# A change to a kernel

A Trainium2 kernel in Tile for eight cores. Each change is traced through the code before it is run; then its result is given, and at the end why.

## The inputs

From the reference program:

~~~python
D_MODEL = 1024
BATCH = 1
SEQ = 512
DEPTH = 2
GRID_W = 64
D_FF = 2816
N_AB = (DEPTH + 1) // 2
N_C = DEPTH // 2
D_POOL = D_MODEL // 2
POOL_WINDOWS = (2, 4, 8, 16)
N_POOL_GROUPS = len(POOL_WINDOWS)
POOL_GROUP = D_POOL // N_POOL_GROUPS
D_SSM = D_MODEL - D_POOL
SSM_GROUP = 16
N_SSM_GROUPS = D_SSM // SSM_GROUP
SSM_STATE = 64
N_HEADS = 16
HEAD_DIM = D_MODEL // N_HEADS
D_ATTN = N_HEADS * HEAD_DIM
MAX_KH = 8
KW = 16
RMS_EPS = 1e-6
DT_MIN = 1e-3
DT_MAX = 1e-1
A_RE_MAX = -1e-4
kernel_name = 'hybrid_pool_s5_natten_macaron'
F32 = jnp.float32
_first_inputs = setup_float32
_narrow_inputs = setup_float32
~~~

The reference program's inputs, by name, type and shape, before any split over the cores:

~~~text
x: bfloat16 [1, 512, 1024]
norm_g: bfloat16 [2, 6, 1024]
ffn_w_gate: bfloat16 [2, 2, 1024, 2816]
ffn_w_up: bfloat16 [2, 2, 1024, 2816]
ffn_w_down: bfloat16 [2, 2, 2816, 1024]
ab_w_in: bfloat16 [1, 1024, 1024]
pool_w: bfloat16 [1, 4, 128, 128]
pool_scale: bfloat16 [1, 512]
ssm_A_re: bfloat16 [1, 2, 32, 64]
ssm_A_im: bfloat16 [1, 2, 32, 64]
ssm_log_dt: bfloat16 [1, 2, 32]
ssm_B_re: bfloat16 [1, 2, 32, 64, 16]
ssm_B_im: bfloat16 [1, 2, 32, 64, 16]
ssm_C_re: bfloat16 [1, 2, 32, 16, 64]
ssm_C_im: bfloat16 [1, 2, 32, 16, 64]
ssm_D: bfloat16 [1, 512]
ssm_w_glu: bfloat16 [1, 512, 512]
ssm_b_glu: bfloat16 [1, 512]
ab_w_out: bfloat16 [1, 1024, 1024]
na_w_qkv: bfloat16 [1, 1024, 3072]
na_rpb: bfloat16 [1, 16, 15, 31]
na_w_out: bfloat16 [1, 1024, 1024]
~~~

## The kernel

This version passes the check below. Parts that the changes do not touch are left out, as marked.

~~~python
import math
import ml_dtypes
import numpy as np
import concourse.bass as bass
from concourse import mybir
BF = mybir.dt.bfloat16
F32 = mybir.dt.float32
I32 = mybir.dt.int32
ALU = mybir.AluOpType
ACTF = mybir.ActivationFunctionType
AX = mybir.AxisListType
RG = [list(range(8))]
EPS = 1e-6
D = 1024
FF = 352
KT = [(0, 128), (128, 128), (256, 96)]
BLOCKS = [(0, [0, 1]), (1, [0, 1, 2]), (2, [1, 2, 3]), (3, [2, 3])]
TWO_PI_HI = 6.28125
TWO_PI_LO = 2.0 * math.pi - 6.28125
_8 = ("core_a", "core_b", "hbm")
def input_shard_spec():
    return {
# ... lines 23 to 38 left out
def _consts():
# ... lines 40 to 42 left out
    for b, ws in BLOCKS:
        for w in ws:
            m = np.zeros((8, 16, 8, 16), np.float32)
            for c_ in range(16):
                c = 16 * b + c_
                cs = min(max(c - 8, 0), 48)
                for k_ in range(16):
                    kc = 16 * w + k_
                    if not (cs <= kc < cs + 16):
                        m[:, c_, :, k_] = -1e30
            masks.append(m.reshape(128, 128)[::-1])
# ... lines 54 to 68 left out
def kernel(tc, ins, outs):
    nc = tc.nc
    V, S, G, T = nc.vector, nc.scalar, nc.gpsimd, nc.tensor
# ... lines 72 to 77 left out
    with ExitStack() as es:
        W = es.enter_context(tc.sbuf_pool(name="wts", bufs=1))
        P1 = es.enter_context(tc.sbuf_pool(name="per", bufs=1))
        WK = es.enter_context(tc.sbuf_pool(name="wk", bufs=2))
        PS = es.enter_context(tc.psum_pool(name="ps", bufs=1))
        def ps_gu(dt=F32, shape=None):
            return PS.tile(shape or [128, 512], dt, name="gu", tag="gu", bufs=3)
        def ps_dn(dt=F32, shape=None):
            return PS.tile(shape or [128, 512], dt, name="dn", tag="dn", bufs=3)
        def ps_mx(dt=F32, shape=None):
            return PS.tile(shape or [128, 512], dt, name="mx", tag="mx", bufs=2)
        def warm(n, w=512, ps=None):
            b = ps or ps_dn()
            for i in range(n):
                T.matmul(b[:, 0:w], ones[:], busy[:, 0:w], start=True, stop=True)
        dma = nc.sync.dma_start
        flow, gate = [], [None]
        SYNC = mybir.DependencyInfo(mybir.DependencyClass.Sync, mybir.DependencyReason.DATA)
        def bulk(**kw):
            d = nc.sync.dma_start(**kw)
            if gate[0]:
                tc.add_manual_dep(d.ins, gate[0].ins.name, SYNC, reason="load pacing")
                gate[0] = None
            if len(flow) >= 2:
                tc.add_manual_dep(d.ins, flow[-2].ins.name, SYNC, reason="load pacing")
            flow.append(d)
# ... lines 104 to 106 left out
        xa = P1.tile([64, 1024], BF, name="xa", tag="s_G1")
        dma(out=xa[:], in_=ins["x"][0])
        sm = P1.tile([128, 320], BF, name="sm")
        nc.scalar.dma_start(out=sm[:], in_=small_d[:])
        ident, rev, iota = sm[:, 0:128], sm[:, 128:256], sm[:, 256:320]
        gn = P1.tile([96, 128], BF, name="gn")
        dma(out=gn[:], in_=ins["norm_g"][:].rearrange("l i (k p) -> (l i k) p", p=128))
        ones = P1.tile([128, 128], BF, name="ones")
        V.memset(ones[:], 1.0)
        busy = P1.tile([128, 512], BF, name="busy")
        G.memset(busy[:], 1.0)
        half = P1.tile([128, 64], BF, name="half")
        V.memset(half[:], 0.5)
        ecst = P1.tile([128, 32], F32, name="ecst")
        V.memset(ecst[:], D * EPS)
        ebc = P1.tile([1, 2, 32], BF, name="ebc")
        EB = [ebc, ebc]
        def eps_bf(e, o):
            G.tensor_copy(o[:, 0], e)
            G.tensor_tensor(o[:, 1], e, o[:, 0], ALU.subtract)
        eps_bf(ecst[0:1], ebc)
        mhalf = P1.tile([128, 1], F32, name="mhalf")
        G.memset(mhalf[:], -0.5)
        pr = P1.tile([32, 128], BF, name="pr")
        V.memset(pr[:], 0.0)
        zz = P1.tile([2, 512], BF, name="zz")
        V.memset(zz[:], 0.0)
        ldt_b = P1.tile([128, 8], BF, name="ldt_b")
        def load_rows():
            for j, nm in ((0, "ssm_A_re"), (8, "ssm_A_im")):
                for hh in range(2):
                    nc.sync.dma_start(out=pr[j:j + 8, 64 * hh:64 * hh + 64], in_=ins[nm][0].rearrange("d g p -> (d g) p"))
            nc.sync.dma_start(out=ldt_b[:], in_=ins["ssm_log_dt"][0].rearrange("d g -> (d g)").partition_broadcast(128))
        wg, wu, wd = [], [], []
        def load_ffn(n, dma=bulk, dma2=None):
            l, i = n // 2, n % 2
            g = W.tile([128, 8, FF], BF, name=f"wg{n}", tag=f"wg{n % 3}")
            u = W.tile([128, 8, FF], BF, name=f"wu{n}", tag=f"wu{n % 3}")
            d = W.tile([128, 3, D], BF, name=f"wd{n}", tag=f"wd{n % 3}")
            gs = ins["ffn_w_gate"][l, i].rearrange("(k p) f -> p k f", p=128)
            us = ins["ffn_w_up"][l, i].rearrange("(k p) f -> p k f", p=128)
            def chunk(k0, k1, dma2=None):
                dma(out=g[:, k0:k1], in_=gs[:, k0:k1])
                (dma2 or dma)(out=u[:, k0:k1], in_=us[:, k0:k1])
            def down(after=None):
                ds_ = ins["ffn_w_down"][l, i]
                xs = [dma(out=d[:, k], in_=ds_[k * 128:k * 128 + 128]) for k in range(2)]
                xs.append(dma(out=d[0:96, 2], in_=ds_[256:352]))
                for x in xs if after else ():
                    tc.add_manual_dep(x.ins, after.ins.name, SYNC, reason="load pacing")
            for k in range(0, 4 if dma2 else 8, 2):
                chunk(k, k + 2, dma2)
            def rest(after):
                x = nc.sync.dma_start(out=g[:, 4:8], in_=gs[:, 4:8])
                tc.add_manual_dep(x.ins, after.ins.name, SYNC, reason="load pacing")
                dma(out=u[:, 4:8], in_=us[:, 4:8])
# ... lines 163 to 169 left out
        bst = P1.tile([128, 8, 16], BF, name="bst")
        cn1 = P1.tile([128, 128], BF, name="cn1")
        pr2 = P1.tile([32, 128], BF, name="pr2")
        V.memset(pr2[:], 0.0)
        brow = P1.tile([128, 512], BF, name="brow")
        wip = W.tile([128, 8, 128], BF, name="wip")
        wz = W.tile([128, 8, 128], BF, name="wz")
        wgr = W.tile([128, 64], BF, name="wgr")
        band = W.tile([128, 4, 512], BF, name="band")
# ... lines 179 to 192 left out
        def load_mix0():
            wgl = W.tile([128, 8, 512], BF, name="wgl")
            for r0 in (0, 4):
                bulk(out=wgl[64:128, r0:r0 + 4], in_=ins["ssm_w_glu"][0][r0 * 64:r0 * 64 + 256].rearrange("(r p) n -> p r n", p=64))
            wo0 = W.tile([128, 8, D], BF, name="wo0")
            for r0 in range(0, 8, 2):
                for hh in range(2):
                    o = 512 * hh + r0 * 64
                    bulk(out=wo0[64 * hh:64 * hh + 64, r0:r0 + 2], in_=ins["ab_w_out"][0][o:o + 128].rearrange("(r p) n -> p r n", p=64))
            ld.update(wgl=wgl, wo0=wo0)
        def load_rpb():
            scr = nc.dram_tensor("rpb_scr", [2, 512], BF)
            dma(out=scr[:], in_=zz[:])
            dma(out=scr[:, 16:481], in_=ins["na_rpb"][0].rearrange("h a b -> h (a b)"))
            Tt = [P1.tile([128, 8, 48], BF, name=f"a_T{hh}") for hh in range(2)]
            for hh in range(2):
                base = scr[:]
                for r in range(8):
                    src = bass.AP(base.tensor, base.offset + hh * 512 + r * 31, [[1, 16], [31, 8], [1, 48]])
                    dma(out=Tt[hh][16 * r:16 * r + 16], in_=src)
            ld.update(Tt=Tt)
        def load_mask():
            mask = W.tile([128, 1280], BF, name="mask", tag="wip")
            bulk(out=mask[:], in_=mask_d[:])
            ld.update(mask=mask)
        def load_attn():
            wqkv = W.tile([128, 8, 3, 128], BF, name="wqkv", tag="wgl")
            for j in range(3):
                bulk(out=wqkv[:, :, j], in_=ins["na_w_qkv"][0][:, bass.ds(pid * 128 + 1024 * j, 128)].rearrange("(k p) f -> p k f", p=128))
            ld.update(wqkv=wqkv)
        def load_wo1():
            wo1 = W.tile([128, 8, D], BF, name="wo1")
            for r0 in range(0, 8):
                bulk(out=wo1[:, r0], in_=ins["na_w_out"][0][r0 * 128:r0 * 128 + 128])
            ld.update(wo1=wo1)
        gT = P1.tile([128, 96], F32, name="gT")
        gG = P1.tile([128, 88], F32, name="gG")
        h, AG_, RV, E2, HG = [None] * 2, [None] * 2, [None] * 2, [None] * 2, [None] * 2
        def gb(l, i, src=None):
            c0 = (l * 6 + i) * 8
            return (src or gT)[:, c0:c0 + 8].unsqueeze(2).to_broadcast([128, 8, 32])
        def wk(shape, dt, nm, bufs=2):
            return WK.tile(shape, dt, name=nm, tag=nm, bufs=bufs)
        def bro(y):
            return y[:].unsqueeze(1).to_broadcast([128, 8, 32])
# ... lines 238 to 250 left out
        def sumsq(sq, ss, e=None):
            if e is not None:
                for j in range(2):
                    T.matmul(ss, ones[0:1], e[0:1, j], start=(j == 0), stop=False)
            for k in range(8):
                T.matmul(ss, ones[:], sq[:, k, :], start=(k == 0 and e is None), stop=(k == 7))
            return ss
        def gather(a, src):
            out = WK.tile([128, 8, 8, 32], BF, name="ag", tag=f"ag{a}", bufs=1)
            o3 = out[:].rearrange("p r k t -> p r (k t)")
            with tc.collective(replica_groups=RG, shared_outs=[o3], sems=1, stream=("g", a)) as cc:
                (sem,) = cc.sems
                inc = cc.remote_dma_broadcast_einops(o3, src[:].rearrange("p k t -> p (k t)"), remote_sem=sem, repeat="R p f -> S p R f")
                cc.wait_inc(sem, inc, acquire=[o3])
            AG_[a] = out
            last_trigger[0] = cc.last_trigger
        def gather_r(a, src):
            out = WK.tile([128, 8, 32], F32, name="rv", tag=f"rv{a}", bufs=1)
            with tc.collective(replica_groups=RG, shared_outs=[out[:]], sems=1, stream=("r", a)) as cc:
                (sem,) = cc.sems
                inc = cc.remote_dma_broadcast_einops(out[:], src, remote_sem=sem, repeat="R p f -> S p R f")
                cc.wait_inc(sem, inc, acquire=[out[:]])
            RV[a] = out
            last_r[0] = cc.last_trigger
        def all_to_all(send, out, stream):
            with tc.collective(replica_groups=RG, shared_outs=[out], sems=1, stream=stream) as cc:
                (sem,) = cc.sems
                inc = cc.remote_dma_broadcast_einops(out, send, remote_sem=sem, rearrange="R p S f -> S p R f")
                cc.wait_inc(sem, inc, acquire=[out])
            last_trigger[0] = cc.last_trigger
        class Chain:
            fast = False
            def __init__(self, a, l, i, nl=None, ni=None, bank=None):
                self.bank = bank
                self.a, self.l, self.i, self.nl, self.ni = a, l, i, nl, ni
                self.e = ecst
                self.f = []
                self.sq = wk([128, 8, 32], BF, "sq", 3)
                self.tG = wk([128, 8, 32], F32, "tG")
                self.tB = wk([128, 8, 32], F32, "tB")
            def take(self, f, k0=0, k1=8):
                ks = slice(k0, k1)
                S.activation(self.sq[:, ks], f, ACTF.Square)
                self.f.append((ks, f))
                if self.ni is not None:
                    V.tensor_tensor(self.tB[:, ks], f, gb(self.l, self.i, gG)[:, ks], ALU.mult)
            def one(self):
                self.sum()
                self.one_a1()
                self.one_a2()
                self.one_b()
            def sum(self):
                eb = None
                if self.fast:
                    eb = EB[self.a] if self.e is not ecst else ebc
                self.ss = sumsq(self.sq, self.bank[:, 256:288], eb)
            def one_a1(self):
                x = self.ss
                if not self.fast:
                    x = wk([128, 32], F32, "xx", 4)
                    V.tensor_tensor(x[:], self.ss, self.e[:], ALU.add)
                self.r = bro(rsq(x))
            def one_a2(self):
                a, r = self.a, self.r
                V.tensor_tensor(self.tB[:], self.tB[:], r, ALU.mult)
                hg = WK.tile([128, 8, 32], BF, name="hn", tag=f"hn{a}", bufs=2)
                self.hg = V.tensor_tensor(hg[:], HG[a][:], self.tB[:], ALU.add)
                gather(a, hg)
            def one_b1(self):
                a = self.a
                for ks, f in self.f:
                    V.tensor_tensor(self.tG[:, ks], f, gb(self.l, self.i)[:, ks], ALU.mult)
                V.tensor_tensor(self.tG[:], self.tG[:], self.r, ALU.mult)
                V.tensor_tensor(h[a][:], h[a][:], self.tG[:], ALU.add)
            def one_b(self):
                self.one_b1()
                self.square()
            def square(self):
                self.sq2 = wk([128, 8, 32], BF, "sq", 3)
                S.activation(self.sq2[:], h[self.a][:], ACTF.Square)
            def two(self):
                a = self.a
                ss = sumsq(self.sq2, self.bank[:, 288:320], ebc if self.fast else None)
                if not self.fast:
                    x = wk([128, 32], F32, "xx", 4)
                    V.tensor_scalar(x[:], ss, D * EPS, None, ALU.add)
                    ss = x[:]
                gather_r(a, rsq(ss)[:])
                E2[a] = wk([128, 32], F32, f"e2{a}")
                V.tensor_scalar(E2[a][:], ss, 144.0 * EPS, None, ALU.mult)
                EB[a] = wk([1, 2, 32], BF, f"eb{a}")
                eps_bf(E2[a][0:1], EB[a])
                n = self.nl * 6 + self.ni + 2
                if n < 12:
                    HG[a] = WK.tile([128, 8, 32], F32, name="hgf", tag=f"hgf{a}", bufs=1)
                    V.tensor_tensor(HG[a][:], h[a][:], gb(0, n), ALU.mult)
        def two64(sq2, ss, n):
# ... lines 348 to 353 left out
            for a in range(2):
# ... lines 355 to 358 left out
                if n < 12:
                    HG[a] = WK.tile([128, 8, 32], F32, name="hgf", tag=f"hgf{a}", bufs=1)
                    V.tensor_tensor(HG[a][:], h[a][:], gb(0, n), ALU.mult)
        class Ffn:
            def __init__(self, n, a):
                self.n, self.a = n, a
                self.act = WK.tile([128, 3, 256], BF, name="act", tag=f"act{a}", bufs=1)
                self.rec = []
                self.ag = AG_[a]
            def gu_k_outer(self):
                gs = [ps_gu() for _ in KT]
                for ks in (range(0, 4), range(4, 8)):
                    order = [(k, kt) for k in ks for kt in range(3)]
                    if ks[0]:
                        order = [(k, kt) for kt in range(3) for k in ks]
                    for k, kt in order:
                        f0, fn = KT[kt]
                        for j, w in enumerate((wg[self.n], wu[self.n])):
                            T.matmul(gs[kt][0:fn, j * 256:(j + 1) * 256], w[:, k, f0:f0 + fn], self.ag[:, :, k, :], start=(k == 0 and j == 0), stop=(k == 7 and j == 1))
                for kt in range(3):
                    self.glu(kt, gs[kt])
            def gu(self, kt):
                g = self.gu_mm(kt, 0)
                self.gu_mm(kt, 1, g)
                self.glu(kt, g)
            def gu_mm(self, kt, j, gu=None):
                n, ag = self.n, self.ag
                f0, fn = KT[kt]
                gu = gu or ps_gu()
                w = (wg[n], wu[n])[j]
                for k in range(8):
                    T.matmul(gu[0:fn, j * 256:(j + 1) * 256], w[:, k, f0:f0 + fn], ag[:, :, k, :], start=(k == 0), stop=(k == 7))
                return gu
            def glu(self, kt, gu):
                self.glu_a(kt, gu)
                self.glu_b(kt, gu)
            def glu_a(self, kt, gu):
                f0, fn = KT[kt]
                gr = wk([128, 256], BF, "gr", 2)
                V.tensor_tensor(gr[0:fn], gu[0:fn, 0:256], RV[self.a][0:fn].rearrange("p r t -> p (r t)"), ALU.mult)
                self.sg = wk([128, 256], BF, "sg", 2)
                S.activation(self.sg[0:fn], gr[0:fn], ACTF.Silu)
            def glu_b(self, kt, gu):
                f0, fn = KT[kt]
                V.tensor_tensor(self.act[0:fn, kt], self.sg[0:fn], gu[0:fn, 256:512], ALU.mult)
            def dn_mm(self, bank, q, kts):
                for kt in kts:
                    f0, fn = KT[kt]
                    for e in range(2):
                        dt = 2 * q + e
                        T.matmul(bank[:, e * 256:(e + 1) * 256], wd[self.n][0:fn, kt, dt * 128:(dt + 1) * 128], self.act[0:fn, kt], start=(kt == 0 and e == 0), stop=(kt == 2 and e == 1))
            def dn_out(self, bank, q):
                p, o = q // 2, 2 * (q % 2)
                if o == 0:
                    self.send = WK.tile([128, 8, 4, 32], BF, name="send", tag=f"send{p}", bufs=1)
                src = bank[:].rearrange("p (e s t) -> p e s t", e=2, s=8)
                dst = self.send[:, :, o:o + 2, :].rearrange("p s e t -> p e s t")
                self.sent = S.activation(dst, src, ACTF.Copy)
                if o:
                    rec = WK.tile([128, 8, 128], BF, name="rec", tag=f"rec{self.a}{p}", bufs=1)
                    all_to_all(self.send[:].rearrange("p s k t -> p s (k t)"), rec[:], ("a", self.a, p))
                    self.rec.append(rec)
            def dn(self, mid=lambda: None):
                bs = [ps_dn() for _ in range(3)]
                for q in range(3):
                    self.dn_mm(bs[q], q, (0, 1))
                for q in range(3):
                    self.dn_mm(bs[q], q, (2,))
                    self.dn_out(bs[q], q)
                mid()
                b3 = ps_dn()
                self.dn_mm(b3, 3, (0, 1, 2))
                self.dn_out(b3, 3)
            def chain(self, l, i, nl=None, ni=None):
                self.c = Chain(self.a, l, i, nl, ni)
                self.c.e = E2[self.a]
                return self.c
# ... lines 436 to 450 left out
        def ssm_pre():
            prp = ps_mx(BF, [128, 32])
            T.transpose(prp[:], pr[:], ident[0:32, 0:32])
            prT = P1.tile([128, 32], F32, name="prT")
            V.tensor_copy(prT[:], prp[:])
            are_b, aim_b = prT[:, 0:8], prT[:, 8:16]
            iof = P1.tile([128, 64], F32, name="iof")
            V.tensor_copy(iof[:], iota)
            yield
            def t8(nm):
                return P1.tile([128, 8], F32, name=nm)
            def TT(*args):
                G.tensor_tensor(*args)
            def TS(*args):
                G.tensor_scalar(*args)
            dt_, ar, th, are = t8("s_dt"), t8("s_ar"), t8("s_th"), t8("s_are")
            S.activation(dt_[:], ldt_b[:], ACTF.Exp)
            mk = P1.tile([128, 9, 8], F32, name="s_mk")
            ak = P1.tile([128, 2, 72], F32, name="s_ak")
# ... lines 470 to 475 left out
            def wrap(x, shape, parts, TT=TT, TS=TS):
                n = P1.tile(shape, I32, name="wn", tag="wn%d" % shape[-1])
                m = P1.tile(shape, F32, name="wm", tag="r2" if shape[-1] == 512 else "wm%d" % shape[-1])
                TS(n[:], x, 1.0 / (2 * math.pi), None, ALU.mult)
                for c in parts:
                    TS(m[:], n[:], c, None, ALU.mult)
                    TT(x, x, m[:], ALU.subtract)
# ... lines 483 to 488 left out
            IN = 0.99999
            def sincos(t, TS=TS):
                S.activation(t[:, 1], t[:, 0], ACTF.Sin, scale=0.5)
                S.activation(t[:, 1], t[:, 1], ACTF.Square)
                S.activation(t[:, 0], t[:, 0], ACTF.Sin, scale=IN)
                TS(t[:, 1], t[:, 1], -2.0, 1.0, ALU.mult, ALU.add)
# ... lines 495 to 500 left out
            d0 = P1.tile([128, 8, 64], F32, name="s_d0")
            S.activation(d0[:], mk[:, 8].unsqueeze(2).to_broadcast([128, 8, 64]), ACTF.Copy)
            G.memset(d0[:, :, 0:1], 0.0)
            sel1 = P1.tile([128, 4, 240], BF, name="sel1")
            sel2 = P1.tile([128, 8, 176], BF, name="sel2")
            yield
            tab = P1.tile([128, 2, 512], F32, name="s_tab")
# ... lines 508 to 510 left out
            L = P1.tile([128, 2, 9, 8], F32, name="s_L")
# ... lines 512 to 523 left out
            bsw = P1.tile([128, 8, 16], BF, name="bsw")
            S.activation(bsw[0:64], bst[64:128], ACTF.Copy, scale=-1.0)
            S.activation(bsw[64:128], bst[0:64], ACTF.Copy)
            bb1 = P1.tile([128, 8, 16], F32, name="s_bb1")
            bb2 = P1.tile([128, 8, 16], F32, name="s_bb2")
            tt = P1.tile([128, 8, 16], F32, name="s_tt")
# ... lines 530 to 537 left out
            Ca = P1.tile([128, 8, 16], BF, name="s_Ca")
            Cb = P1.tile([128, 8, 16], BF, name="s_Cb")
            sh = [128, 4, 8, 16]
            u1 = WK.tile(sh, F32, name="u1", tag="u1", bufs=1)
            u2 = P1.tile(sh, F32, name="u2", tag="u2")
            def lam(x, lo, reverse, gs):
                v = x[:, lo:lo + 8, gs]
                if reverse:
                    v = v[:, ::-1]
                return v.rearrange("p k g -> p g k").unsqueeze(3).to_broadcast(sh)
            def bc(x, gs):
                return x[:, gs].unsqueeze(2).to_broadcast(sh)
            brev, bm1, bm2 = [], [], []
            for d in range(2):
                gs = slice(4 * d, 4 * d + 4)
                B = P1.tile([128, 4, 15, 16], BF, name=f"s_Br{d}")
# ... lines 554 to 566 left out
            T.matmul(cps[64:128, 1, :], cn1[:, 0:64], ident, start=True, stop=True)
            V.tensor_copy(Ca[0:64], cps[0:64, 0].rearrange("p (g h) -> p g h", h=16))
            V.tensor_scalar(Ca[64:128], cps[64:128, 0].rearrange("p (g h) -> p g h", h=16), -1.0, None, ALU.mult)
            V.tensor_scalar(Cb[:], cps[:, 1].rearrange("p (g h) -> p g h", h=16), -1.0, None, ALU.mult)
            G1 = P1.tile([128, 8, 8, 16], BF, name="s_G1")
            G2 = P1.tile([128, 8, 8, 16], BF, name="s_G2")
            v1 = P1.tile(sh, F32, name="v1", tag="r1")
            v2 = P1.tile(sh, F32, name="v2", tag="r2")
            def g_one(E, out, A_, B_, op, d, t1, t2):
                gs = slice(4 * d, 4 * d + 4)
                E.tensor_tensor(t1[:], bc(A_, gs), lam(Lre, 1, d == 1, gs), ALU.mult)
                E.tensor_tensor(t2[:], bc(B_, gs), lam(Lim, 1, d == 1, gs), ALU.mult)
                E.tensor_tensor(out[:, gs], t1[:], t2[:], op)
            g1f = lambda d: g_one(G, G1, Ca, Cb, ALU.add, d, u1, u2)
            g2f = lambda E, d: g_one(E, G2, Cb, Ca, ALU.subtract, d, *((u1, u2) if E is G else (v1, v2)))
            tcat.update(g1f=g1f, g2f=g2f, sel1=sel1)
            yield
            tpw = ps_mx(BF, [128, 8, 128])
            for k in range(8):
                T.transpose(tpw[:, k, :], wip[:, k, :], ident)
            wipT = P1.tile([128, 8, 128], BF, name="wipT", tag="r1")
            S.activation(wipT[:], tpw[:], ACTF.Copy)
            yield
            wps = ps_mx()
            for k in range(8):
                T.matmul(wps[:, k * 64:(k + 1) * 64], wipT[:, k, :], wgr[:], start=True, stop=True)
            S.activation(wz[:, :, 0:64], wps[:].rearrange("p (k d) -> p k d", k=8), ACTF.Copy)
            prp = ps_mx(BF, [128, 32])
            T.transpose(prp[:], pr2[:], ident[0:32, 0:32])
            prU = P1.tile([128, 32], F32, name="prU")
            V.tensor_copy(prU[:], prp[:])
            drf, psf = prU[:, 4:8], prU[0:64, 8:9]
            yield
            tps = []
            for d, B in enumerate(brev):
                j0 = 0 if d == 0 else 7
                tp = ps_gu(BF, [128, 4, 128])
                for g in range(4):
                    T.transpose(tp[:, g, :], B[:, g, j0:j0 + 8].rearrange("p k h -> p (k h)"), ident)
                tps.append(tp)
            M = P1.tile([128, 4, 128], BF, name="s_M")
            mp = ps_gu(F32, [128, 4, 128])
            for g in range(4):
                for t in range(8):
                    for d in range(2):
                        T.matmul(mp[:, g, t * 16:(t + 1) * 16], brev[d][:, g, 7 - t:15 - t].rearrange("p k h -> p (k h)"), Ca[:, 4 * d + g, :], start=(d == 0), stop=(d == 1))
            for d, tp in enumerate(tps):
                b1 = P1.tile([128, 4, 128], BF, name=f"s_bm1{d}")
                b2 = P1.tile([128, 4, 128], BF, name=f"s_bm2{d}")
                S.activation(b1[:], tp[:], ACTF.Copy)
                S.activation(b2[:, :, 0:64], tp[:, :, 64:128], ACTF.Copy)
                S.activation(b2[:, :, 64:128], tp[:, :, 0:64], ACTF.Copy, scale=-1.0)
                bm1.append(b1), bm2.append(b2)
            yield
            for g in range(4):
                V.scalar_tensor_tensor(M[:, g], ident, drf[:, g:g + 1], mp[:, g], ALU.mult, ALU.add)
            sincos(tab, V.tensor_scalar)
            tcat.update(sel1=sel1, sel2=sel2, psf=psf, tab=tab, d0=d0, bm1=bm1, bm2=bm2, G1=G1, G2=G2, M=M)
            yield
        zt = P1.tile([128, 8, 2, 32], BF, name="zt")
        zmark = [None]
        def zproj(a):
            zp = ps_dn()
            for k in range(8):
                T.matmul(zp[:, 0:256], wz[:, k, :], AG_[a][:, :, k, :], start=(k == 0), stop=(k == 7))
            zmark[0] = V.tensor_tensor(zt[:, :, a, :], zp[:, 0:256].rearrange("p (r t) -> p r t", r=8), RV[a][:], ALU.mult)
        us = P1.tile([128, 4, 64], BF, name="us", tag="us")
        def up_half(a):
            up = ps_dn()
            zc = zt[:, :, a, :].rearrange("p r (c t) -> p t r c", t=8)
            for g in range(4):
                for t in range(8):
                    T.matmul(up[:, g * 32:(g + 1) * 32], tcat["sel1"][:, g, 112 - 16 * t:240 - 16 * t], zc[:, t], start=(t == 0), stop=(t == 7))
            V.tensor_copy(us[:].rearrange("p g (r a c) -> p g r a c", r=8, a=2)[:, :, :, a], up[:, 0:128].rearrange("p (g r c) -> p g r c", g=4, r=8))
        def mixer0():
            c = tcat
            zf = zt[:].rearrange("p r a t -> p (r a t)")
            up_half(1)
            xps = []
            for d in range(2):
                xp, xs = ps_gu(), ps_dn()
                for g in range(4):
                    col = slice(g * 64, (g + 1) * 64)
                    rhs = us[:, g, :] if d == 0 else us[:, g, ::-1]
                    T.matmul(xp[:, col], c["bm1"][d][:, g, :], rhs, start=True, stop=True)
                    T.matmul(xs[:, col], c["bm2"][d][:, g, :], rhs, start=True, stop=True)
                xps.append((xp, xs))
            tq = ps_mx(BF, [128, 4, 128])
            for j in range(4):
                T.transpose(tq[:, j, :], zf[:, j * 128:(j + 1) * 128], ident)
            qT = P1.tile([128, 4, 128], BF, name="qT")
            S.activation(qT[:], tq[:], ACTF.Copy)
            yp = ps_gu()
            for g in range(4):
                T.matmul(yp[:, g * 64:g * 64 + 64], c["M"][:, g, :], us[:, g, :], start=(g == 0), stop=False)
            pp = ps_mx()
            for j in range(4):
                T.matmul(pp[:], qT[:, j, :], band[:, j, :], start=(j == 0), stop=(j == 3))
            yg = P1.tile([128, 512], BF, name="yg")
            S.activation(yg[0:64], pp[0:64], ACTF.Copy, scale=c["psf"])
            warm(1)
            r1 = P1.tile([128, 512], F32, name="r1", tag="r1")
            r2 = P1.tile([128, 512], F32, name="r2", tag="r2")
            p1 = P1.tile([128, 8, 64], BF, name="p1", tag="p1")
            p2 = P1.tile([128, 8, 64], BF, name="p2", tag="p2")
            for d in range(2):
                xp, xs = xps[d]
                if d:
                    warm(6)
                co = slice(256 * d, 256 * d + 256)
                gd = slice(4 * d, 4 * d + 4)
                ctab, stab = c["tab"][:, 1, co], c["tab"][:, 0, co]
                V.tensor_tensor(r1[:, co], xp[:, 0:256], ctab, ALU.mult)
                V.tensor_tensor(r2[:, co], xs[:, 0:256], stab, ALU.mult)
                V.tensor_tensor(r1[:, co], r1[:, co], r2[:, co], ALU.add)
                V.tensor_tensor_scan(r2[:, co], c["d0"][:, gd].rearrange("p g c -> p (g c)"), r1[:, co], 0.0, ALU.mult, ALU.add)
                E = G if d == 0 else V
                E.tensor_tensor(p2[:, gd].rearrange("p g c -> p (g c)"), r2[:, co], stab, ALU.mult)
                V.tensor_tensor(p1[:, gd].rearrange("p g c -> p (g c)"), r2[:, co], ctab, ALU.mult)
                for g in range(4):
                    o = g * 64
                    for G_, p_ in ((c["G1"], p1), (c["G2"], p2)):
                        w_ = G_[:, 4 * d + g].rearrange("p t h -> p (t h)")
                        last = d == 1 and g == 3 and p_ is p2
                        if d == 0:
                            T.matmul(yp[:, o + 1:o + 64], w_, p_[:, g, 0:63], start=False, stop=last)
                        else:
                            T.matmul(yp[:, o:o + 63], w_, p_[:, 4 + g, 0:63][:, ::-1], start=False, stop=last)
            ye = P1.tile([128, 4, 64], BF, name="ye")
            S.activation(ye[:].rearrange("p g c -> p (g c)"), yp[:, 0:256], ACTF.Gelu_apprx_tanh)
            yv = yg[64:128].rearrange("p (c t) -> p t c", t=8)
            for e in range(2):
                yt = ps_gu()
                for t in range(4):
                    for g in range(4):
                        T.matmul(yt[:, t * 64:(t + 1) * 64], c["sel2"][:, 4 * e + t, 48 - 16 * g:176 - 16 * g], ye[:, g, :], start=(g == 0), stop=(g == 3))
                src = yt[64:128, 0:256].rearrange("p (t c) -> p t c", t=4)
                if e == 0:
                    S.activation(yv[:, 0:4], src, ACTF.Copy, scale=0.5)
                else:
                    V.tensor_scalar(yv[:, 4:8], src, 0.5, None, ALU.mult)
            yr = P1.tile([128, 8, 64], BF, name="yr")
            all_to_all(yg[:].rearrange("p (s t) -> p s t", s=8), yr[:], "m")
            warm(10)
            gl = ps_mx()
            for m in range(4):
                T.matmul(gl[:, m * 64:(m + 1) * 64], brow[64:65, m * 128:(m + 1) * 128], half[64:65], start=True, stop=False)
                for r in range(8):
                    T.matmul(gl[:, m * 64:(m + 1) * 64], ld["wgl"][64:128, r, m * 128:(m + 1) * 128], yr[64:128, r, :], start=False, stop=(r == 7))
            warm(3)
            tg = P1.tile([128, 4, 2, 64], BF, name="tg", tag="tg")
            yh = [P1.tile([128, 8, 32], BF, name=f"yh{a}", tag=("zt", "qT")[a]) for a in range(2)]
            for a in range(2):
                S.activation(yh[a][0:64], yr[0:64, :, 32 * a:32 * a + 32], ACTF.Copy)
            glv = gl[:, 0:256].rearrange("p (m a t) -> p m a t", m=4, a=2)
            yv = yr[64:128].rearrange("p (m e) (a t) -> p m e a t", e=2, a=2)
            for a in range(2):
                for e in range(2):
                    S.activation(tg[64:128, :, e, 32 * a:32 * a + 32], glv[64 * e:64 * e + 64, :, a], ACTF.Tanh)
                for e in range(2):
                    V.scalar_tensor_tensor(yh[a][64:128].rearrange("p (m e) t -> p m e t", e=2)[:, :, e], tg[64:128, :, e, 32 * a:32 * a + 32], 1.0, yv[:, :, e, a], ALU.add, ALU.mult)
            return yh
        def post_mixer(w, src, l):
            mps = [ps_mx() for _ in range(2)]
            cs = []
            for a in range(2):
                cs.append(Chain(a, l, 3, l, 4, (ps_gu, ps_dn)[a]()))
            def proj(a, d0, d1):
                for dt in range(d0, d1):
                    for r in range(8):
                        T.matmul(mps[a][:, dt * 32:(dt + 1) * 32], w[:, r, dt * 128:(dt + 1) * 128], src(r, a), start=(r == 0), stop=(r == 7))
            cs[0].fast = cs[1].fast = True
            fb = ps_gu()
            f1 = mps[1][:, 0:256].rearrange("p (k t) -> p k t", t=32)
            proj(0, 0, 8)
            cs[0].take(mps[0][:, 0:256].rearrange("p (k t) -> p k t", t=32))
            if l == 0:
                proj(1, 0, 1)
            else:
                warm(1, 512, fb)
            cs[0].sum()
            cs[0].one_a1()
            cs[0].one_a2()
            cs[0].one_b1()
            if l == 0:
                proj(1, 1, 8)
                cs[1].take(f1)
                cs[0].square()
                table(ACTF.Silu)
                warm(5, 512, fb)
            else:
                warm(4, 512, fb)
                proj(1, 0, 8)
                cs[1].take(f1)
                cs[0].square()
                warm(2, 512, fb)
            cs[1].sum()
            cs[0].two()
            cs[1].one_a1()
            cs[1].one_a2()
            cs[1].one_b()
            cs[0].fast = cs[1].fast = False
            return cs
        acat = {}
        acat["tm"] = []
        def attn_mask(hh):
            m = P1.tile([128, 10, 8, 16], BF, name=f"a_m{hh}", tag="s_tab" if hh == 0 else "wn512")
            nb = 0
            for b, ws in BLOCKS:
                n = len(ws)
                lo = 16 * (ws[0] - b + 1)
                G.tensor_tensor(m[:, nb:nb + n], ld["Tt"][hh][:, :, lo:lo + 16 * n].rearrange("p i (w k) -> p w i k", k=16),
                                ld["mask"][:, nb * 128:(nb + n) * 128].rearrange("p (w i k) -> p w i k", w=n, i=8), ALU.add)
                nb += n
            acat["tm"].append(m)
        def attn_zero():
            qz = [P1.tile([128, 4, 8, 16], BF, name=f"a_q{i}", tag=f"s_bm1{i}") for i in range(2)]
            vz = [P1.tile([128, 4, 128], BF, name=f"a_v{i}", tag=f"s_bm2{i}") for i in range(2)]
            for t in qz + vz:
                G.memset(t[:], 0.0)
            acat.update(qz=qz, vz=vz)
        kT = P1.tile([128, 2, 4, 8, 16], BF, name="a_k", tag="zt2")
        def qkv_mm(a):
            ag = AG_[a]
            qk = ps_gu()
            for j in range(2):
                for k in range(8):
                    T.matmul(qk[:, j * 256:(j + 1) * 256], ld["wqkv"][:, k, j], ag[:, :, k, :], start=(k == 0), stop=(k == 7))
            vp = ps_gu()
            for k in range(8):
                T.matmul(vp[:, 0:256], ld["wqkv"][:, k, 2], ag[:, :, k, :], start=(k == 0), stop=(k == 7))
            return qk, vp
        def qkv(a, mm=None):
            qz, vz = acat["qz"], acat["vz"]
            ag = AG_[a]
            rv = RV[a][:].rearrange("p r (w c) -> p w r c", w=2)
            qk, vp = mm or qkv_mm(a)
            v4 = qk[:].rearrange("p (j r w c) -> p j w r c", j=2, r=8, w=2)
            for w in range(2):
                zmark[0] = V.tensor_tensor(kT[:, :, 2 * a + w], v4[:, :, w], rv[:, w].unsqueeze(1).to_broadcast([128, 2, 8, 16]), ALU.mult)
            vt = wk([128, 2, 8, 16], BF, "a_vt")
            V.tensor_tensor(vt[:].rearrange("p w r c -> p r w c"), vp[:, 0:256].rearrange("p (r w c) -> p r w c", r=8, w=2), RV[a][:].rearrange("p r (w c) -> p r w c", w=2), ALU.mult)
            for hh in range(2):
                hs = slice(64 * hh, 64 * hh + 64)
                S.activation(qz[hh][hs, 2 * a:2 * a + 2], kT[hs, 0, 2 * a:2 * a + 2], ACTF.Copy, scale=0.125)
            vq = ps_mx(BF, [128, 2, 128])
            for w in range(2):
                T.transpose(vq[:, w, :], vt[:, w].rearrange("p r c -> p (r c)"), ident)
            for hh in range(2):
                hs = slice(64 * hh, 64 * hh + 64)
                S.activation(vz[hh][:, 2 * a:2 * a + 2, hs], vq[:, :, hs], ACTF.Copy)
        def attention():
            qz, vz, tm = acat["qz"], acat["vz"], acat["tm"]
            os_ = [P1.tile([128, 8, 32], BF, name=f"a_os{a}", tag=("yg", "zt")[a]) for a in range(2)]
            orv = [P1.tile([128, 8, 32], BF, name=f"a_or{a}", tag=("yr", "qT")[a]) for a in range(2)]
            items, nb = [], 0
            for b, ws in BLOCKS:
                items += [(b, ws, nb, hh) for hh in range(2)]
                nb += len(ws)
            st = [{} for _ in items]
            ops = {}
            def score(i):
                b, ws, nb, hh = items[i]
                n = len(ws)
                sp = ps_gu()
                T.matmul(sp[:, 0:n * 128], rev, tm[hh][:, nb:nb + n].rearrange("p w i k -> p (w i k)"), start=True, stop=False)
                T.matmul(sp[:, 0:n * 128], qz[hh][:, b].rearrange("p r c -> p (r c)"), kT[:, 1, ws[0]:ws[0] + n].rearrange("p w r c -> p (w r c)"), start=False, stop=True)
                mx = wk([128, 1], F32, "a_mx", 3)
                V.tensor_reduce(mx[:], sp[:, 0:n * 128], AX.X, ALU.max, negate=True)
                st[i].update(sp=sp, mx=mx)
            def expo(i):
                n = len(items[i][1])
                pe = wk([128, 384], BF, "a_p", 3)
                sm_ = wk([128, 1], F32, "a_s", 3)
                S.activation(pe[:, 0:n * 128], st[i]["sp"][:, 0:n * 128], ACTF.Exp, bias=st[i]["mx"][:], accum_out=sm_[:])
                st[i].update(pe=pe, sm=sm_)
            def diag(i):
                V.reciprocal(st[i]["sm"][:], st[i]["sm"][:])
                st[i]["dg"] = wk([128, 128], BF, "a_d", 3)
                V.tensor_scalar(st[i]["dg"][:], ident, st[i]["sm"][:], None, ALU.mult)
            def flip(i):
                n = len(items[i][1])
                tp = ps_dn()
                for j in range(n):
                    T.matmul(tp[:, j * 128:(j + 1) * 128], st[i]["pe"][:, j * 128:(j + 1) * 128], st[i]["dg"][:], start=True, stop=True)
                pt = wk([128, 384], BF, "a_pt", 3)
                S.activation(pt[:, 0:n * 128], tp[:, 0:n * 128], ACTF.Copy)
                st[i]["pt"] = pt
            def value(i):
                b, ws, nb, hh = items[i]
                n = len(ws)
                if hh == 0:
                    ops[b] = ps_mx() if b else ps_dn()
                op = ops[b]
                for j in range(n):
                    T.matmul(op[:, 0:128], vz[hh][:, ws[j], :], st[i]["pt"][:, j * 128:(j + 1) * 128], start=(hh == 0 and j == 0), stop=(hh == 1 and j == n - 1))
                if hh == 1:
                    a, o = b // 2, 16 * (b % 2)
                    V.tensor_copy(os_[a][:, :, o:o + 16], op[:, 0:128].rearrange("p (r c) -> p r c", c=16))
                    if o:
                        all_to_all(os_[a][:], orv[a][:], ("m", "n")[a])
            for i in range(2):
                score(i)
                expo(i)
            yield
            diag(0)
            diag(1)
            yield
            flip(0)
            flip(1)
            yield
            value(0)
            value(1)
            yield
            for i in range(2, len(items) + 3):
                if 4 <= i < 10:
                    diag(i - 2)
                if i < 8:
                    score(i)
                if 4 <= i < 10:
                    flip(i - 2)
                if i < 8:
                    expo(i)
                if i >= 5:
                    value(i - 3)
            acat["orv"] = orv
            yield
        def start():
            xps = ps_gu(BF, [128, 8, 64])
            for k in range(8):
                T.transpose(xps[:, k, :], xa[:, k * 128:(k + 1) * 128], ident[0:64, 0:64])
            gps = ps_mx(BF, [128, 96])
            T.transpose(gps[:], gn[:], ident[0:96, 0:96])
            V.tensor_scalar(gT[:], gps[:], 12.0, None, ALU.mult)
            warm(3)
            hg = []
            for a in range(2):
                t = WK.tile([128, 8, 32], BF, name="hn", tag=f"hn{a}", bufs=2)
                x_sent = V.tensor_tensor(t[:], xps[:, :, a * 32:(a + 1) * 32], gb(0, 0), ALU.mult)
                gather(a, t)
            ld["rest"](x_sent)
            for a in range(2):
                h[a] = P1.tile([128, 8, 32], F32, name=f"h{a}")
                V.tensor_copy(h[a][:], xps[:, :, a * 32:(a + 1) * 32])
            for l in range(2):
                for i in (1, 5):
                    c0 = (l * 6 + i) * 8
                    V.tensor_scalar(gT[:, c0:c0 + 8], gT[:, c0:c0 + 8], 0.5, None, ALU.mult)
            V.tensor_tensor(gG[:], gT[:, 0:88], gT[:, 8:96], ALU.mult)
            sq2 = P1.tile([128, 8, 64], BF, name="sq64b", tag="p2")
            for a in range(2):
                S.activation(sq2[:, :, 32 * a:32 * a + 32], h[a][:], ACTF.Square)
            warm(2)
            two64(sq2, ps_dn()[:, 64:128], 2)
            ld["down"](rlast[0])
            load_small()
            load_mix0()
            load_ffn(1)
            load_rpb()
            warm(3)
            next(sp_)
        def weave(f, kt, c):
            c.ffn.idsum()
            g = f.gu_mm(kt, 0)
            c.sum()
            f.gu_mm(kt, 1, g)
            c.one_a1()
            f.glu_a(kt, g)
            c.one_a2()
            f.glu_b(kt, g)
            c.one_b()
        def ffn_pair(n, post, pending=None, mid=lambda j: None, c2=None):
            f0 = Ffn(n, 0)
            two = lambda: None
            if n == 0:
                f0.gu_k_outer()
                next(sp_)
                table(ACTF.Silu)
                warm(8)
            elif c2:
                f0.gu(0)
                f0.gu(1)
                c2[1].two()
                f0.gu(2)
            else:
                f0.gu(0)
                weave(f0, 1, pending)
                f0.gu(2)
                two = pending.two
            f0.dn(two)
            c0 = f0.chain(*post)
            c0.ffn = f0
            mid(0)
            if n in (1, 2):
                with tc.issue_after(last_trigger[0].ins):
                    attn_mask(0) if n == 1 else attn_zero()
            f1 = Ffn(n, 1)
            f1.gu(0)
            weave(f1, 1, c0)
            mid(1)
            f1.gu(2)
            f1.dn(c0.two)
            if n == 1:
                with tc.issue_after(last_trigger[0].ins):
                    attn_mask(1)
            c1 = f1.chain(*post)
            c1.ffn = f1
            return c0, c1
        def table(fn):
            d = wk([1, 1], F32, "dum", 2)
            S.activation(d[:], ecst[0:1, 0:1], fn)
        def finish_pending(c):
            c.ffn.idsum(split=True)
            c.one()
            if c.ni is not None:
                c.two()
        ov = outs[0][0].rearrange("(r a t) d -> a t r d", r=8, a=2)
        class Last:
            def __init__(self, ffn, l, i):
                self.ffn, self.a, self.l, self.i = ffn, ffn.a, l, i
                self.e = E2[ffn.a]
            def pre(self):
                hh = h[self.a]
                self.hi = wk([128, 8, 32], BF, "sq", 3)
                self.lo = P1.tile([128, 8, 32], BF, name="hlo", tag=f"p{self.a + 1}")
                S.activation(self.hi[:], hh[:], ACTF.Copy)
                V.tensor_tensor(self.lo[:], hh[:], self.hi[:], ALU.subtract)
                e32 = wk([128, 4, 32], F32, "e32", 1)
                V.scalar_tensor_tensor(e32[:], self.e[:].unsqueeze(1).to_broadcast([128, 4, 32]), 9.0 / 64.0, ident.rearrange("p (j t) -> p j t", j=4), ALU.mult, ALU.mult)
                self.et = wk([128, 1], F32, "et", 2)
                V.tensor_reduce(self.et[:], e32[:].rearrange("p j t -> p (j t)"), AX.X, ALU.add)
            def turn_h(self):
                self.hT = P1.tile([128, 256], F32, name="hT", tag="s_tab" if self.a == 0 else "r1")
                ps = ps_mx()
                for k in range(8):
                    o = ps[32 * (k // 2):32 * (k // 2) + 32, (k % 2) * 128:(k % 2 + 1) * 128]
                    T.matmul(o, self.hi[:, k, :], ident, start=True, stop=False)
                    T.matmul(o, self.lo[:, k, :], ident, start=False, stop=True)
                S.activation(self.hT[:], ps[:, 0:256], ACTF.Copy)
            def take(self, f, k0=0, k1=8):
                ks = slice(k0, k1)
                if k0 == 0:
                    self.sq = wk([128, 8, 32], BF, "sq", 3)
                    self.tg = P1.tile([128, 8, 32], BF, name="tgl", tag="us")
                S.activation(self.sq[:, ks], f, ACTF.Square)
                V.tensor_tensor(self.tg[:, ks], f, gb(self.l, self.i)[:, ks], ALU.mult)
            def turn(self):
                ss = self.bank[:, 256:258]
                tp = ps_gu()
                for q in range(2):
                    for j in range(4):
                        for k in range(4 * q, 4 * q + 4):
                            T.matmul(ss[32 * j:32 * j + 32, q:q + 1], self.sq[:, k, :], ones[:, 0:1], start=(k == 4 * q), stop=(k == 4 * q + 3))
                    for k in range(4 * q, 4 * q + 4):
                        T.matmul(tp[32 * (k // 2):32 * (k // 2) + 32, (k % 2) * 128:(k % 2 + 1) * 128], self.tg[:, k, :], ident, start=True, stop=True)
                x = wk([128, 1], F32, "xl", 2)
                V.scalar_tensor_tensor(x[:], ss[:, 0:1], 9.0 / 64.0, self.et[:], ALU.mult, ALU.add)
                V.scalar_tensor_tensor(x[:], ss[:, 1:2], 9.0 / 64.0, x[:], ALU.mult, ALU.add)
                r = wk([128, 1], F32, "rl", 2)
                G.tensor_tensor(r[:], x[:], mhalf[:], ALU.pow)
                self.fo = WK.tile([128, 256], BF, name="fo", tag=f"u{self.a + 1}", bufs=1)
                V.scalar_tensor_tensor(self.fo[:], tp[:, 0:256], r[:], self.hT[:], ALU.mult, ALU.add)
            def send(self):
                a = self.a
                fin = W.tile([128, 8, 256], BF, name=f"fin{a}", tag=f"wo{a}")
                for ps in ([slice(0, 128)], [slice(0, 64), slice(64, 128)])[a]:
                    with tc.collective(replica_groups=RG, shared_outs=[fin[ps]], sems=1, stream=("r" if ps.start else "g", a)) as cc:
                        (sem,) = cc.sems
                        inc = cc.remote_dma_broadcast_einops(fin[ps], self.fo[ps], remote_sem=sem, repeat="R p f -> S p R f")
                        cc.wait_inc(sem, inc, acquire=[fin[ps]])
                    if a == 0:
                        self.fin = fin
                        return
                    for j in range(ps.start // 32, ps.stop // 32):
                        dma(out=ov[a][:, :, j * 256:(j + 1) * 256], in_=fin[32 * j:32 * j + 32])
        def ffn_last(n, c2):
            f0 = Ffn(n, 0)
            f0.gu(0)
            f0.gu(1)
            c2[1].two()
            f0.gu(2)
            f1 = Ffn(n, 1)
            f0.c = l0 = Last(f0, 1, 5)
            f1.c = l1 = Last(f1, 1, 5)
            l0.pre()
            l1.pre()
            def mid():
                l0.turn_h()
                l1.turn_h()
            f0.dn(mid)
            f1.gu(0)
            f1.gu(1)
            f0.idsum()
            g = f1.gu_mm(2, 0)
            l0.turn()
            f1.gu_mm(2, 1, g)
            f1.glu(2, g)
            l0.send()
            f1.dn()
            for j in range(4):
                d = dma(out=ov[0][:, :, j * 256:(j + 1) * 256], in_=l0.fin[32 * j:32 * j + 32])
                if j == 0:
                    tc.add_manual_dep(d.ins, f1.sent.ins.name, SYNC, reason="store after the exchange")
            warm(3)
            f1.idsum(split=True)
            l1.turn()
            l1.send()
        ENG = {mybir.EngineType.PE, mybir.EngineType.DVE, mybir.EngineType.Activation}
        with tc.manual_schedule(engines=ENG):
            sp_ = ssm_pre()
            start()
            next(sp_)
            table(ACTF.Silu)
            def mid0(j):
                next(sp_)
                if j == 1:
                    with tc.issue_after(last_trigger[0].ins):
                        tcat["g1f"](0)
            c0, c1 = ffn_pair(0, (0, 1, 0, 2), mid=mid0)
            with tc.issue_after(last_trigger[0].ins):
                tcat["g1f"](1)
            next(sp_)
            zproj(0)
            c1.ffn.idsum(split=True)
            c1.fast = True
            c1.one()
            up_half(0)
            with tc.issue_after(last_trigger[0].ins):
                tcat["g2f"](G, 1)
            next(sp_)
            warm(3)
            c1.two()
            with tc.issue_after(last_r[0].ins):
                tcat["g2f"](G, 0)
            next(sp_)
            table(ACTF.Gelu_apprx_tanh)
            warm(5)
            zproj(1)
            yr = mixer0()
            c2 = post_mixer(ld["wo0"], lambda r, a: yr[a][:, r, :], 0)
            gate[0] = c2[1].hg
            load_mask()
            load_ffn(2)
            load_attn()
            load_wo1()
            load_ffn(3)
            c0, c1 = ffn_pair(1, (0, 5, 1, 0), c2=c2)
            c0, c1 = ffn_pair(2, (1, 1, 1, 2), pending=c1)
            table(ACTF.Exp)
            qkv(0)
            c1.ffn.idsum(split=True)
            c1.fast = True
            c1.sum()
            c1.one_a1()
            c1.one_a2()
            at = attention()
            next(at)
            warm(9)
            c1.one_b()
            next(at)
            c1.two()
            next(at)
            mm = qkv_mm(1)
            next(at)
            qkv(1, mm)
            next(at)
            table(ACTF.Silu)
            c2 = post_mixer(ld["wo1"], lambda r, a: acat["orv"][a][:, r, :], 1)
            ffn_last(3, c2)
~~~

## The check

Each version is built for the chip and then run in the instruction-level simulator with its race detector on. The run must end, and the outputs must be finite and agree with the reference within bounds. A version can fail by a data race, a semaphore race, a deadlock, NaN or inf, wrong values, a read of memory that it has not written, or a refusal by the build. The simulator fills memory that was never written with NaN and refuses most reads of bytes that still belong to an earlier tile. Tile gives a tile its slot at its first write; tiles of one tag take their slots in the order in which the code first writes them, while other ready work may be reordered; a deadlock over slots is found when the kernel is built.

## Change 1, to the kernel above

~~~diff
--- before.py
+++ after.py
@@ -764,7 +764,6 @@
             cs[0].two()
             cs[1].one_a1()
             cs[1].one_a2()
-            cs[1].one_b()
             cs[0].fast = cs[1].fast = False
             return cs
         acat = {}
@@ -945,9 +944,10 @@
                 warm(8)
             elif c2:
                 f0.gu(0)
+                c2[1].one_b()
                 f0.gu(1)
-                c2[1].two()
                 f0.gu(2)
+                two = c2[1].two
             else:
                 f0.gu(0)
                 weave(f0, 1, pending)
@@ -1042,9 +1042,10 @@
         def ffn_last(n, c2):
             f0 = Ffn(n, 0)
             f0.gu(0)
+            c2[1].one_b()
             f0.gu(1)
+            f0.gu(2)
             c2[1].two()
-            f0.gu(2)
             f1 = Ffn(n, 1)
             f0.c = l0 = Last(f0, 1, 5)
             f1.c = l1 = Last(f1, 1, 5)
~~~

### Trace

1. The diff, hunk by hunk.
 - `post_mixer`: `cs[1].one_b()` is removed. It read `mps[1]` (tag mx), wrote `tG` and `h[1]`, and wrote `sq2` (tag sq, 3 slots).
 - `ffn_pair`, `elif c2` branch: `c2[1].one_b()` is added after `f0.gu(0)`. `c2[1].two()` leaves its place before `f0.gu(2)` and becomes `two`, which runs as `mid` of `f0.dn(two)`. It touches the chain's PSUM bank columns 288:320, `rv1`, `E2[1]`, `EB[1]` and `HG[1]`.
 - `ffn_last`: `one_b()` is added after `f0.gu(0)`, and `two()` now follows `f0.gu(2)`. Same buffers.

2. Removed `one_b`: who needs its results earlier? `square` writes `sq2`, read only by `two`. `h[1]` is next read by `square`, by `two` (`HG[1]`) and by `l1.pre()`. In both callers `one_b` precedes all of these. `self.r` and `self.f` are set by `one_a1` and `take` inside `post_mixer`. `fast` is False by then, as it already was at `two`. No name is missing.

3. Does holding `mps[1]` longer starve tag mx (2 slots)? Between `post_mixer` and the new `one_b`, the code runs only `f0.gu(0)`, which takes `ps_gu`. The next printed mx users come after `one_b1` has read `f1`. Nothing on PE before that read needs the slot.

4. Tag sq, 3 slots, by first write: `cs[0].sq`, `cs[1].sq`, `cs[0].sq2`, `cs[1].sq2`. The fourth needs `cs[0].sq`, last read by `cs[0].sum()`, which lies earlier on PE. It is free in time.

5. Which PSUM bank does `c2[1]` carry? `cs.append(Chain(a, l, 3, l, 4, (ps_gu, ps_dn)[a]()))` gives a=1 a tile of tag dn, `bufs=3`. Its first write is `cs[1].sum()` into columns 256:288. Its last accesses are in `two`: `sumsq(self.sq2, self.bank[:, 288:320], ...)` on PE, then a VectorE read into `x`. The tile therefore keeps one dn slot until `two` is done. PSUM has 8 banks per partition, as the Trainium skill's PSUM page states, and the tags use 3+3+2, so dn has exactly three.

6. `f0.dn(two)` in `ffn_pair(1, ...)`, run by hand. `bs = [ps_dn() for _ in range(3)]` asks for three dn tiles; slots are given at first write.
 - q=0: `dn_mm(bs[0], 0, (0, 1))` takes the second dn slot.
 - q=1: `dn_mm(bs[1], 1, (0, 1))` takes the third slot.
 - q=2: `dn_mm(bs[2], 2, (0, 1))` needs a fourth, since `c2[1].bank` still holds the first.

7. Which of the three holders can release?
 - `bs[0]` is released after `dn_out(bs[0], 0)`, which needs `dn_mm(bs[0], 0, (2,))`; that matmul is later on PE.
 - `bs[1]` likewise needs its kt=2 matmul, later on PE.
 - `c2[1].bank` needs `two`, called by `mid()` after the second q loop, so its PE matmuls are later still.
 Could PE run one of these first? The code sits under `tc.manual_schedule(engines=ENG)`, and ENG contains `EngineType.PE`, so PE keeps the written order. Each possible release lies behind the blocked matmul: a cycle over slots.

8. Did the earlier placement avoid this? There, `two()` stood before `f0.gu(2)`, so the bank's last PE access preceded `bs[0]`, and three slots were available. The `pending` path also passes `two` into `dn`, but its bank is set in `idsum`, which is left out; that path is unchanged and its tag is not needed here.

9. `ffn_last`: `two()` comes after `f0.gu(2)` and before `f0.dn(mid)`, so the bank is released before three dn tiles are written. `Last.__init__` reads `E2[ffn.a]` after `two` has set `E2[1]`, and `l1.pre()` reads `h[1]` after `one_b`. This hunk closes clean.

10. Readers of `rv1` in `ffn_pair`: `f1.gu(0)` reads `RV[1]` after `f0.dn(two)` has traced the gather, so the Python reference is the new one. No stale value appears.

11. Weighing: data order, names and the other tags hold. The dn tag needs four live tiles in three slots with PE order fixed, on every schedule and independently of data. The forecast is a deadlock over slots, met at the build in the first `ffn_pair` with `c2`.

Verdict before the run: it deadlocks (chance of passing: 4 in 100).

### Result

The version deadlocked.

~~~text
concourse.bass_interp.DeadlockException: Deadlock detected!
Tile ag_1989 (needed by I-1990, InstRemoteDMABroadcastHostgenTriggerAnt from kernel.py::261) is waiting for a slot of tag 'ag1' of pool 'wk' (bufs=1); all of that tag's slots are held by ag_1500.
Tile dn_1622 (needed by I-1631, InstMatmult from kernel.py::409) is waiting for a slot of tag 'dn' (without tag= or offset=, a tile's tag is its name) of pool 'ps' (bufs=3); all of that tag's slots are held by dn_1271, dn_1620, dn_1621.
If the tiles on a line above must be live at the same time, raise bufs= for their tag or give some of them another tag.
Core 0, ins I-1632, InstMatmult from kernel.py::409 deadlocked waiting for instruction I-1631, InstMatmult from kernel.py::409 to start in instruction I-1632
Core 0, ins I-1633, InstMatmult from kernel.py::409 deadlocked waiting for instruction I-1631, InstMatmult from kernel.py::409 to start in instruction I-1633
Core 0, ins I-1638, InstActivation from kernel.py::416 deadlocked waiting for instruction I-1636, InstMatmult from kernel.py::409 to complete in instruction I-1638
Core 0, ins I-1638, InstActivation from kernel.py::416 deadlocked waiting for instruction I-1635, InstMatmult from kernel.py::409 to complete in instruction I-1638
Core 0, ins I-1639, InstMatmult from kernel.py::409 deadlocked waiting for instruction I-1636, InstMatmult from /opt
~~~

## Trying a fix

Steps 6 and 7 found this fault. `dn_1622` is `bs[2]`; `dn_1620` and `dn_1621` are `bs[0]` and `bs[1]`; `dn_1271` is `c2[1].bank`, held by `two = c2[1].two`. The `ag1` line follows from the stuck PE. `two` must run before `dn`.

~~~diff
--- before.py
+++ after.py
@@ -948,5 +948,5 @@
                 f0.gu(1)
                 f0.gu(2)
-                two = c2[1].two
+                c2[1].two()
             else:
                 f0.gu(0)
~~~

With `two()` run after `f0.gu(2)`, the bank's last PE write and its VectorE read precede the three tiles of `dn`, so three dn slots suffice, as in `ffn_last`. `one_b()` stays deferred and `two()` stays later than it was. Tags gu and sq keep their order of first writes. What remains is a race or slot wait around the moved `rv1` exchange or the longer life of `mps[1]`, for which the printed lines show no path. Chance of passing: 90 in 100.

The patched version passed the check.

The run confirms that three `dn` slots suffice with `two()` ahead of `dn`; the patched version was not run on a chip. The patch cures the fault and gives up running `two` as `mid` inside `dn`. "`two` must run before `dn`" is too strong: before the third tile's first matmul is enough. "The `ag1` line follows from the stuck PE" is likely, not shown. The `one_b` moves were tested only together.

## Why change 1 failed

Under `tc.manual_schedule(engines=ENG)` TensorE keeps the written order, so a tile whose last use is written behind the first writes of others of its tag counts among the live tiles, and `bufs=3` allows three. The rule comes from the code and Tile's slots, not from a limit on timing. Before the change, `c2[1].two()` stood before `f0.gu(2)`, so the old bank's last use preceded all of `dn`.

On a chip. The build stops while the instructions are being ordered, so no program exists and nothing reaches a chip.

The trace in hindsight. Steps 5 to 7 decided it.

Step 8's remark on the `pending` path holds: the diff leaves that path as it stands in the passing kernel, so the tag set in `idsum` decides nothing about this change. Step 3's "the code runs only `f0.gu(0)`" is false: for layer 0 `load_mask`, `load_ffn`, `load_attn` and `load_wo1` run between too; none printed takes an mx tile, so its closing holds. Step 1's "Same buffers" for `ffn_last` is false in one point: there `n = self.nl * 6 + self.ni + 2` is 12, so `if n < 12` fails and `two` writes no `HG[1]`. The verdict does not rest on it.

The trace did not foresee the `ag1` line. The failing run settles that the third `bs` tile gets no slot; the passing run of the patched version settles that the moved `one_b` calls, with `two` ahead of `dn`, do no harm in the simulator.

To carry over. When the last use of a PSUM tile is moved later, for example into a callback, look at each tile of its tag whose first write now comes before that use. At each such write, count the tiles of the tag whose last use is still to come, the moved one and the new one included, against `bufs`, wherever the engine's order is fixed by the manual schedule.
